# Transformer stack ending in a routed mixture of eight experts

A Trainium2 kernel in Tile, and a series of changes to it. Each change is traced through the code, then its result is given.

The kernel runs hybrid layers, pooling mix, feed-forward and sparse attention, then a mixture of experts. In `moe_layer` a main generator steps through E[0] to E[4] and a light generator through E[5] to E[7], each `NF` = 7 blocks long, interleaved by `rate`. Each step loads weights with `wload`, multiplies on TensorE into `mm` or `acc` PSUM banks, applies Silu on ScalarE and the gate product on VectorE, transposes in `mid`, and accumulates in `down`. Gathered tokens, PT matrices and hidden blocks live in pool `exp`, and selected loads borrow its slots through `K.spare`, keyed by load number. The framework derives semaphores from tile accesses, and a tag's tiles take their slots in code order.

## The inputs

The reference program's inputs, by name, type and shape:

~~~text
x: float32 [1, 256, 1024]
norm1_g: float32 [2, 1024]
w_in: float32 [2, 1024, 3600]
conv_w: float32 [2, 5, 1024]
gate_i_b: float32 [2, 8]
gate_f_b: float32 [2, 8]
head_norm_g: float32 [2, 512]
w_out: float32 [2, 1024, 1024]
norm2_g: float32 [2, 1024]
w_up: float32 [2, 1024, 4096]
w_down: float32 [2, 4096, 1024]
final_g: float32 [1024]
ln_g_2: float32 [2, 2, 1024]
ln_b_2: float32 [2, 2, 1024]
pool_w_2: float32 [1, 4, 256, 256]
pool_scale_2: float32 [1, 1024]
nsa_w_in_2: float32 [1, 1024, 2608]
nsa_pe_k_2: float32 [1, 32, 64]
nsa_w1_k_2: float32 [1, 2048, 128]
nsa_w2_k_2: float32 [1, 128, 64]
nsa_pe_v_2: float32 [1, 32, 64]
nsa_w1_v_2: float32 [1, 2048, 128]
nsa_w2_v_2: float32 [1, 128, 64]
nsa_w_out_2: float32 [1, 1024, 1024]
ffn_w_gu_2: float32 [1, 1024, 5632]
ffn_w_down_2: float32 [1, 2816, 1024]
moe_router_2: float32 [1, 1024, 8]
moe_w_gu_2: float32 [1, 8, 1024, 7168]
moe_w_down_2: float32 [1, 8, 3584, 1024]
~~~

## The kernel

This version passes the check below. Parts that the changes do not touch are left out, as marked.

~~~python
import math
from contextlib import ExitStack
import numpy as np
import concourse.bass as bass
import concourse.tile as tile
from concourse import mybir
from concourse.bass import ds
F32 = mybir.dt.float32
F32R = mybir.dt.float32r
BF16 = mybir.dt.bfloat16
I32 = mybir.dt.int32
AF = mybir.ActivationFunctionType
OP = mybir.AluOpType
AX = mybir.AxisListType
T, D = 256, 1024
KT = D // 128
ALPHA = 4.0 ** 0.25
NEG = -1.0e30
BIG = 3.0e38
POOL_W = (2, 4, 8, 16)
FE = 3584
FF2 = 2816
NE = 8
# ... lines 24 to 41 left out
def _consts():
# ... lines 43 to 63 left out
    A = np.zeros((4, T, T))
# ... lines 65 to 72 left out
    ccos, csin = np.tile(ccos, (1, 4)), np.tile(csin, (1, 4))
# ... lines 74 to 87 left out
    c4 = _pack([("su", su[:128, :128]), ("iota", np.tile(i[:128], (128, 1))),
                ("tri", np.tile(tri.reshape(1, 64), (128, 1))),
                ("first", np.tile([1000.0] + [0.0] * 7, (128, 1))),
                ("lim", np.array([[128.0, 192, 128, 256, 256, 64, 32, 256]])),
                ("i8", np.tile(np.arange(8), (128, 1))),
                ("i8p", np.tile(np.repeat(np.arange(8), 8), (128, 1)))])
# ... lines 94 to 97 left out
def wide(pool, n, size, dt=F32, **kw):
    return pool.tile([128, size // 4], dt, **kw)[:, :n]
def bc(ap, n):
    return ap[..., None].to_broadcast(list(ap.shape) + [n])
def wload(K, src, kt, n, cut=1):
    raw = K.spare.pop(K.loads)() if K.loads in K.spare else K.raw.tile([128, 2048], F32, name="raw", tag="raw")
# ... lines 104 to 111 left out
def wsplit(K, v, kt, n, perm=None, cut=1):
    nc = K.nc
    hi = K.hl.tile([128, 2048], F32R, name="whi", tag="whi")[:, :kt * n].rearrange("p (k n) -> p k n", k=kt)
    lo = K.hl.tile([128, 2048], F32R, name="wlo", tag="wlo")[:, :kt * n].rearrange("p (k n) -> p k n", k=kt)
# ... lines 116 to 129 left out
class Raw:
    def __init__(self, K, src, kt, n):
        self.per = min(kt, 2048 // n)
        self.parts = [wload(K, src[:, k:k + self.per, :], self.per, n) for k in range(0, kt, self.per)]
    def __call__(self, k, c0, c1):
        return self.parts[k // self.per][:, k % self.per, c0:c1]
class W:
    def __init__(self, K, src, kt, n, perm=None, per=None, cut=1):
# ... lines 138 to 140 left out
        for k0 in range(0, kt, per):
            q = min(per, kt - k0)
            self.parts.append(wsplit(K, wload(K, src[:, k0:k0 + q, :], q, n, cut), q, n, perm, cut))
    def __call__(self, k, c0, c1):
        hi, lo = self.parts[k // self.per]
        return hi[:, k % self.per, c0:c1], lo[:, k % self.per, c0:c1]
class Packed:
    def __init__(self, ap, per, k0=0, k1=None, n=slice(None)):
        self.ap, self.per, self.k0, self.n = ap, per, k0, n
    def __getitem__(self, at):
# ... lines 151 to 157 left out
def rows_kt(src):
    return src.rearrange("(k p) n -> p k n", p=128)
def mm3(nc, ps, l, r, start, stop):
    nc.tensor.matmul(ps, l[0], r[0], start=start, stop=False)
    nc.tensor.matmul(ps, l[0], r[1], start=False, stop=False)
    nc.tensor.matmul(ps, l[1], r[0], start=False, stop=stop)
def bank(K, tag):
    return K.ps.tile([128, 512], F32, name=tag, tag=tag, bufs=K.banks[tag])
def any_bank(K):
    K.flip = not K.flip
    return bank(K, "mm" if K.flip else "mx")
def evac_hl(K, dst_hi, dst_lo, ps):
    return (K.nc.scalar.activation(dst_hi, ps, AF.Copy),
            K.nc.vector.tensor_tensor(dst_lo, ps, dst_hi.bitcast(F32), op=OP.subtract))
def transpose_hl(K, xT, src, t, nk, k0=0):
    for q in range(0, nk, 4):
        n = min(4, nk - q)
# ... lines 175 to 180 left out
def inv_sqrt(K, out, in_):
    n = in_.shape[1]
    return K.nc.gpsimd.tensor_tensor(out, in_, K.mhalf[:in_.shape[0], 0:1].to_broadcast([in_.shape[0], n]), op=OP.pow)
def row_bc(K, pool, src, n, name=None, tag=None, tile=None):
    t = pool.tile([128, n], F32, name=name, tag=tag or name) if tile is None else tile
# ... lines 186 to 188 left out
def rms_factor(K, x, fill=None):
    nc = K.nc
    ss = K.xp.tile([128, 4], F32, name="ss", tag="ss", bufs=2)
    junk = K.xp.tile([128, 512], BF16, name="junk", tag="junk")
# ... lines 193 to 205 left out
def layer_norm(K, pool, x, g, b, out, fill=None, done=None, hold=()):
    nc = K.nc
    st = pool.tile([128, 16], F32, name="lnst", tag="lnst", bufs=2)
    mv = pool.tile([128, 4], F32, name="lnmv", tag="lnmv", bufs=2)
# ... lines 210 to 224 left out
    return last
def out_rows(K, wo, yT, k0, nk, x, scale=None, ws=None, tiles=(0, 1)):
    ws = ws or [W(K, wo[:, q:q + 2, :], 2, 1024) for q in range(k0, k0 + nk, 2)]
    for t in tiles:
# ... lines 229 to 237 left out
class Halves:
    def __init__(self, pool, name):
        self.h = [pool.tile([128, KT // 2, 2, T], F32R, name=f"{name}{q}", tag=f"{name}{q}") for q in range(2)]
# ... lines 241 to 246 left out
def new_xT(pool, name="xT"):
    return Halves(pool, name)
def tok(xT, k, t):
    return xT[:, k, 0, t * 128:(t + 1) * 128], xT[:, k, 1, t * 128:(t + 1) * 128]
def chan(xT, k):
    return xT[:, k, 0, :], xT[:, k, 1, :]
def gemm_cm(K, ps, w, c0, m, xT, nk=KT):
    for k in range(nk):
        mm3(K.nc, ps, w(k, c0, c0 + m), chan(xT, k), k == 0, k == nk - 1)
def gemm_tm(K, ps, w, c0, n, xT, t, nk=KT, k0=0, first=True, last=True):
    for k in range(nk):
        mm3(K.nc, ps, tok(xT, k0 + k, t), w(k, c0, c0 + n), first and k == 0, last and k == nk - 1)
def residual(K, x, acc, t, scale):
    def fill(h):
        o = x[:, t, h * 512:(h + 1) * 512]
        K.nc.vector.scalar_tensor_tensor(o, o, scale, acc[t][h], op0=OP.mult, op1=OP.add)
    return fill
def acc_banks(K):
    return [[bank(K, "acc") for _ in range(2)] for _ in range(2)]
def down_chunk(K, acc, w, hT, nk, first, last, tiles=(0, 1)):
    for t in tiles:
        for h in range(2):
            gemm_tm(K, acc[t][h], w, h * 512, 512, hT, t, nk=nk, first=first, last=last)
def rope_cm(K, pool, ps, cos, sin, perm, out, name="rp", scale=1.0, tag="mm"):
    nc = K.nc
    n = ps.shape[1]
    if tag is None:
        sw = pool.tile([128, n], F32, name=name + "r", tag=name + "r", bufs=2)
        for q in range(4):
            nc.scalar.activation(sw[32 * q:32 * q + 32], ps[32 * (q ^ 1):32 * (q ^ 1) + 32], AF.Copy, scale=scale)
        nc.vector.scalar_tensor_tensor(out, ps, scale, cos, op0=OP.mult, op1=OP.mult)
        nc.vector.tensor_tensor(sw, sw, sin, op=OP.mult)
        nc.vector.tensor_tensor(out, out, sw, op=OP.add)
        return
    raw = pool.tile([128, n], F32, name=name + "r", tag=name + "r", bufs=2)
    nc.scalar.activation(raw, ps, AF.Copy, scale=scale)
    sw = bank(K, tag)[:, :n]
    nc.tensor.matmul(sw, perm, raw, start=True, stop=True)
    tmp = pool.tile([128, n], F32, name=name + "t", tag=name + "t", bufs=1)
    nc.vector.tensor_tensor(tmp, sw, sin, op=OP.mult)
    nc.vector.tensor_tensor(out, raw, cos, op=OP.mult)
    nc.vector.tensor_tensor(out, out, tmp, op=OP.add)
def softmax_rows(K, pool, s, mask, out, lsum):
    nc = K.nc
    mn = pool.tile([128, 1], F32, name="mn", bufs=4)
    nc.vector.tensor_tensor_reduce(out, s, mask, 1.0, BIG, op0=OP.add, op1=OP.min, accum_out=mn)
    nc.scalar.activation(out, out, AF.Exp, bias=mn, scale=-1.0, accum_out=lsum)
def dilated_half(K, pool, cst, qT, kT, v, yT, hq):
    nc = K.nc
    yA = pool.tile([128, 2, 256], F32, name="yA", tag="hm", bufs=2)
    lsum = pool.tile([128, 2, 4], F32, name="lsum", bufs=2)
    lc = cst("lc")
    po = bank(K, "mx").rearrange("p (t h d) -> p t h d", t=2, h=4)
    for hh in range(4):
        h = hq * 4 + hh
        pb = 64 * (h % 2)
        ps = bank(K, "acc")
        pt = ps.rearrange("p (j i) -> p j i", j=2)
        pT = pool.tile([128, 2, 256], F32, name="pT", bufs=2)
        sm = pool.tile([128, 2, 256], F32, name="sm", bufs=2)
        for t in range(2):
            s = ps[:, t * 256:(t + 1) * 256]
            nc.tensor.matmul(s, qT[pb:pb + 64, h // 2, t * 128:(t + 1) * 128], kT[pb:pb + 64, h // 2, :],
                             start=True, stop=True)
            softmax_rows(K, pool, s, lc[:, t * 256:(t + 1) * 256], sm[:, t, :], lsum[:, t, hh:hh + 1])
        for t in range(2):
            for j in range(2):
                nc.tensor.transpose(pt[:, j, t * 128:(t + 1) * 128], sm[:, t, j * 128:(j + 1) * 128], K.ident)
        if hh % 2:
            nc.vector.tensor_copy(pT, pt)
        else:
            nc.scalar.activation(pT, pt, AF.Copy)
        for t in range(2):
            for j in range(2):
                nc.tensor.matmul(po[:, t, hh, :], pT[:, j, t * 128:(t + 1) * 128],
                                 v[:, j, h * 64:(h + 1) * 64], start=j == 0, stop=j == 1)
    nc.vector.reciprocal(lsum, lsum)
    for t in range(2):
        nc.vector.tensor_tensor(yA[:, t, :].rearrange("p (h d) -> p h d", h=4), po[:, t], bc(lsum[:, t, :], 64),
                                op=OP.mult)
    rows_T(K, yT, [yA[:, t, :] for t in range(2)], 2, 4 + 2 * hq)
def rows_T(K, yT, src, nk, k0, tiles=(0, 1)):
    ps = bank(K, "mx")[:, :nk * 256].rearrange("p (k i) -> p k i", k=nk)
    for k in range(nk):
# ... lines 331 to 334 left out
def conv_silu(K, pool, ps, taps, out):
    nc = K.nc
    y = pool.tile([128, 256], F32, name="cy", tag="rpr", bufs=2)
# ... lines 338 to 344 left out
    e = pool.tile([128, 256], F32, name="ce", bufs=2)
    nc.scalar.activation(e, y, AF.Tanh)
    nc.vector.scalar_tensor_tensor(out, e, 1.0, y, op0=OP.add, op1=OP.mult)
def gate_rows(K, pool, cst, gT, S):
# ... lines 349 to 352 left out
    ga = pool.tile([128, 4, 256], F32, name="ga", tag="qa")
    gb = pool.tile([128, 4, 256], F32, name="gb", tag="qb")
    gm = pool.tile([36, 256], F32, name="gm")
# ... lines 356 to 358 left out
    R = lambda q: gm if q == M else (ga if q < 4 else gb)[:36, q % 4, :]
# ... lines 360 to 385 left out
    col = pool.tile([128, 2, 2, 36], F32, name="gcol", bufs=1)
    nc.vector.tensor_copy(col, pt)
    S.col, S.M = col, R(M)
def mlstm_head(K, pool, cst, qT, kT, v1, gs, S, yT, h):
# ... lines 390 to 399 left out
    w = pool.tile([128, 6, 128], F32, name="mw", tag="mw", bufs=2)
# ... lines 401 to 413 left out
    hm = pool.tile([128, 2, 2, 128], F32, name="hm", tag="hm", bufs=2)
    ss = pool.tile([128, 3, 2], F32, name="mss", bufs=2)
    for t in range(2):
        po = bank(K, "acc")[:, :258].rearrange("p (d c) -> p d c", d=2)
        for d in range(2):
            if t == d:
                nc.tensor.matmul(po[:, d, :], wd[:, d, t], v1[:, t, h, :], start=True, stop=True)
            else:
                nc.tensor.matmul(po[:, d, :], wo[:, d], v1[:, d, h, :], start=True, stop=False)
                nc.tensor.matmul(po[:, d, :], wd[:, d, t], v1[:, t, h, :], start=False, stop=True)
        dn = pool.tile([128, 2], F32, name="dn", bufs=4)
        en = S.col[:, 1, t, :].rearrange("p (d c) -> p d c", c=4)[:, 0:9:8, h]
        nc.vector.scalar_tensor_tensor(dn, po[:, :, 128], -1.0, en, op0=OP.mult, op1=OP.max)
        nc.vector.tensor_tensor(dn, po[:, :, 128], dn, op=OP.max)
        nc.vector.reciprocal(dn, dn)
        o = hm[:, 0, t, :]
        nc.scalar.activation(o, po[:, 0, 0:128], AF.Copy, scale=dn[:, 0:1])
        nc.vector.scalar_tensor_tensor(o, po[:, 1, 0:128], dn[:, 1:2], o, op0=OP.mult, op1=OP.add)
        nc.scalar.activation(hm[:, 1, t, :], o, AF.Square, accum_out=ss[:, 0, t:t + 1])
    nc.vector.tensor_scalar(ss[:, 1, :], ss[:, 0, :], 4.0 / 128, 4e-6, op0=OP.mult, op1=OP.add)
# ... lines 434 to 439 left out
def first_weights(K, A, L):
    return W(K, rows_kt(A["w_in"][L])[:, :, 1024:1536], KT, 512, per=2 if L == 0 else None)
def hybrid_layer(K, x, L, A, cst, prm, n2g, gbias, rs, wv, late, pool2, ahead):
    nc = K.nc
    w_in = rows_kt(A["w_in"][L])
    with ExitStack() as es:
        pool = es.enter_context(K.tc.tile_pool(name=f"hy{L}", reuse_waits="tile", bufs=1))
        xn = pool.tile([128, 2, D], F32, name="xn", tag="xn")
        yT = new_xT(pool, name="yT")
        v1 = pool.tile([128, 2, 4, 129], F32, name="v1")
# ... lines 450 to 470 left out
        gT = pool.tile([16, 256], F32, name="gT")
        nc.scalar.activation(gT, ps, AF.Identity, bias=gbias[:, L:L + 1])
        S = Ctx()
        gate_rows(K, pool, cst, gT, S)
        K.hold = []
        gs = pool.tile([128, 2, 512], F32, name="gs", tag="gs")
        hg = row_bc(K, pool, A["head_norm_g"][L], 512, "hg")
        def gate_out(t, ps):
            nc.scalar.activation(gs[:, t, :], ps, AF.Tanh, scale=0.5)
            nc.vector.scalar_tensor_tensor(gs[:, t, :], gs[:, t, :], 1.0, hg, op0=OP.add, op1=OP.mult)
        mqk = pool.tile([128, 2, 4, 256], F32, name="mqk", tag="xn")
# ... lines 482 to 489 left out
        def head(h):
            mlstm_head(K, pool, cst, mqk[0], mqk[1], v1, gs, S, yT, h)
        wo = rows_kt(A["w_out"][L])
        av = pool.tile([128, 2, 512], F32, name="av")
        qk = [pool.tile([128, 4, 256], F32, name=nm, tag=tg) for nm, tg in (("aqT", "qa"), ("akT", "qb"))]
# ... lines 495 to 502 left out
        def attend(hq):
            dilated_half(K, pool, cst, qk[0], qk[1], av, yT, hq)
# ... lines 505 to 519 left out
    junk = pool.tile([128, D], F32, name="sq")
    relu = lambda: pool.tile([128, 512], F32, name="relu", bufs=2)
# ... lines 522 to 542 left out
    NF = 8
    def up(f):
        w = w0 if f == 0 else W(K, wu[:, :, f * 512:(f + 1) * 512], KT, 512)
        K.hold = K.hold if f == 0 else []
        hT = pool.tile([128, 4, 2, T], F32R, name="hT", bufs=2)
# ... lines 548 to 557 left out
    def down(f, hT, *t):
        w = W(K, wd[:, f * 4:f * 4 + 4, :], 4, 1024)
        return lambda *t: down_chunk(K, acc, w, hT, 4, f == 0, f == NF - 1, t)
# ... lines 561 to 568 left out
        def fill(h):
            o = x[:, t, h * 512:(h + 1) * 512]
            nc.vector.scalar_tensor_tensor(o, acc[t][h], r2[:, 2, t:t + 1], o, op0=OP.mult, op1=OP.add)
# ... lines 572 to 574 left out
def pool_ahead(K, A, pool):
    nc = K.nc
    P = Ctx()
# ... lines 578 to 584 left out
    pc = pool.tile([128, C2.shape[1]], F32, name="poolc")
# ... lines 586 to 590 left out
def pool_mix(K, x, rs, P, pool):
# ... lines 592 to 594 left out
    x0 = pool.tile([128, 2, D], F32, name="x0")
# ... lines 596 to 612 left out
        def fill(h):
            o = x0[:, t, h * 512:(h + 1) * 512]
            nc.vector.scalar_tensor_tensor(o, o, ALPHA, pg[h], op0=OP.mult, op1=OP.add)
# ... lines 616 to 618 left out
def ffn_layer(K, x, A, hold):
    nc = K.nc
    with ExitStack() as es:
        pool = es.enter_context(K.tc.tile_pool(name="ffn", reuse_waits="tile", bufs=1))
# ... lines 623 to 637 left out
        NF = FF2 // 256
        def first():
            hT = pool.tile([128, 2, 2, T], F32R, name="hT", bufs=3)
            sg = pool.tile([128, 512], F32, name="sg", bufs=2)
# ... lines 642 to 649 left out
        def up(f):
            w1 = W(K, wg[:, :, f * 256:(f + 1) * 256], KT, 256)
            w2 = W(K, wg[:, :, FF2 + f * 256:FF2 + (f + 1) * 256], KT, 256)
            hT = pool.tile([128, 2, 2, T], F32R, name="hT", bufs=3)
# ... lines 654 to 657 left out
            sg = pool.tile([128, 512], F32, name="sg", bufs=2)
# ... lines 659 to 664 left out
        def down(f, hT):
            w = W(K, wd[:, f * 2:f * 2 + 2, :], 2, 1024)
            return lambda *t: down_chunk(K, acc, w, hT, 2, f == 0, f == NF - 1, t)
# ... lines 668 to 682 left out
def causal_group(K, pool, diag, q, k, v, po, tiles):
    nc = K.nc
    ls = pool.tile([128, 2, 4], F32, name="nls", bufs=4)
    c0, c1 = 128 * tiles[0], 384 if tiles[-1] else 128
    for i in range(4):
        ps = pt = bank(K, "acc")
        sm = pool.tile([128, 384], F32, name="nsm", bufs=3)
        pT = pool.tile([128, 384], F32, name="npT", bufs=2)
# ... lines 691 to 707 left out
def gated(K, pool, yg, po, r, first, tiles=(0, 1)):
# ... lines 709 to 713 left out
    tmp = pool.tile([128, 2, 4, 64], F32, name="ntmp", bufs=2)[:, s]
    K.nc.vector.tensor_tensor(tmp, po, bc(r, 64), op=OP.mult)
    K.nc.vector.tensor_tensor(yg, yg, tmp, op=OP.add)
def compressed_pair(K, pool, cst, qT, gp, kcb, vcb, gcol, yg, first):
# ... lines 718 to 723 left out
    sc = pool.tile([128, 2, 8, 32], F32, name="sc", bufs=1)
    cv = cst("cv").rearrange("p (t n) -> p t n", t=2)[:, :, None, :].to_broadcast([128, 2, 8, 32])
    nc.vector.tensor_tensor(sc, ps.rearrange("p t a i n -> p t (a i) n"), cv, op=OP.add)
    mx = pool.tile([128, 3, 2, 8], F32, name="cmx", bufs=2)
# ... lines 728 to 735 left out
    pcT = pool.tile([128, 512], F32, name="pcT", tag="kcr", bufs=1)
# ... lines 737 to 748 left out
def nsa_layer(K, x, A, route):
    nc = K.nc
    with ExitStack() as es:
        pool = es.enter_context(K.tc.tile_pool(name="nsa", reuse_waits="tile", bufs=1))
        qT = pool.tile([128, 2, 4, 256], F32, name="qT")
        yg = [pool.tile([128, 2, 4, 64], F32, name=f"yg{g}") for g in range(4)]
        lg, lb = (pool.tile([128, D], F32, name=n) for n in ("lng", "lnb"))
        vv = [pool.tile([128, 2, 4, 64], F32, name=f"vv{n}") for n in range(2)]
        ct = pool.tile([128, C3.shape[1]], F32, name="c3")
        cst = lambda n: ct[:O3[n][1], O3[n][0]:O3[n][0] + O3[n][2]]
        small = wide(pool, 160, 640 + 128, name="small")
        yTs = [pool.tile([128, 2, 2, T], F32R, name=f"yT{n}") for n in range(2)]
# ... lines 761 to 774 left out
        kT = [pool.tile([128, 2, 256], F32, name=f"kT{n}") for n in range(2)]
        gc = pool.tile([128, 2, 48], F32, name="gc")
        gcol = gc.rearrange("p t (h b) -> p t h b", b=3)
        kcb = pool.tile([128, 2, 2, 32], F32, name="kcb")
        vcb = pool.tile([128, 4, 4, 64], F32, name="vcb")
# ... lines 780 to 784 left out
        def gates():
# ... lines 786 to 788 left out
            gt = pool.tile([128, 2, 256], F32, name="gt", tag="kcr", bufs=1)[:48, 0, :]
# ... lines 790 to 802 left out
        def hidden(n):
# ... lines 804 to 807 left out
            rb = pool.tile([128, 2, 256], F32, name="kcr", tag="kcr", bufs=1)
# ... lines 809 to 812 left out
            blk = pool.tile([128, 16, 4, 15], F32, name="blk", bufs=1)
# ... lines 814 to 828 left out
            h = pool.tile([128, 60], F32, name=f"hid{n}")
            e = pool.tile([128, 60], F32, name="hide", bufs=2)
            hr = pool.tile([128, 60], F32, name="hidr", bufs=2)
# ... lines 832 to 835 left out
        def compressed():
            nc.gpsimd.memset(kcb, 0.0)
            nc.gpsimd.memset(vcb, 0.0)
            w2d = pool.tile([128, 2, 64], F32, name="w2d")
# ... lines 840 to 843 left out
            kc = pool.tile([128, 60], F32, name="kc")
# ... lines 845 to 896 left out
        S = Route(K, A) if route else None
# ... lines 898 to 903 left out
    def __init__(self, tile):
        self.tile, self.at = tile, 0
# ... lines 906 to 913 left out
class Route:
    def __init__(self, K, A):
        nc = K.nc
        self.K, self.off, n = K, {}, C4.shape[1]
        self.sc = sc = Scratch(K.xTp.tile([128, KT * T], F32, name="route", tag="xT0"))
        self.xT = K.xTp.tile([128, KT, T], F32, name="rxT", tag="xT1")
# ... lines 920 to 923 left out
        onsu = K.xp.tile([128, 256], F32R, name="onsu", tag="junk")
# ... lines 925 to 929 left out
        self.msk = K.xp.tile([128, 2, 8], F32R, name="msk", tag="msk")
# ... lines 931 to 958 left out
    def place(self, t):
        K, nc, Q, m = self.K, self.K.nc, self.Q, self.msk
        pr = bank(K, "acc")[:, :8]
        if t:
            nc.tensor.matmul(pr, self.on, m[:, 0, :], start=True, stop=False)
        ranked = nc.tensor.matmul(pr, self.su, m[:, t, :], start=t == 0, stop=True)
        nc.vector.tensor_tensor(Q[:, 2 + t, :], pr, self.off[t], op=OP.add)
        if t:
            pl = bank(K, "acc")[:, :8]
            for q in range(2):
                nc.tensor.matmul(pl, self.on, m[:, q, :], start=q == 0, stop=q == 1)
            nc.vector.tensor_copy(Q[:, 1, :], pl)
        return ranked
def route_order(K, pool, S):
# ... lines 973 to 1003 left out
    R = wide(pool, 48, 192 + 64, name="R").rearrange("p (a b) -> p a b", a=6)
# ... lines 1005 to 1007 left out
    ri = pool.tile([1, 17], I32, name="ri")
# ... lines 1009 to 1013 left out
    cw = pool.tile([128, 8, 2, 2], F32R, name="cw")
# ... lines 1015 to 1018 left out
class Tile:
    def __init__(self, s0, kind):
        self.s0, self.kind = s0, kind
        self.m = {"f": 128, "h": 64, "s": 64, "q": 32}[kind]
        self.full = kind in "sq"
        self.xg, self.P, self.sb, self.sg, self.hT = None, None, False, {}, {}
    def take(self, o):
        self.xg, self.PT, self.cs = o.xg, o.PT, o.cs
def buffer(K, pool, name, i, shape, dt, bufs):
    b = K.boxes.get(name)
    return b[i % len(b)] if b else pool.tile(shape, dt, name=name, bufs=bufs)
def select(K, pool, R, p, tl, tiles=(0, 1)):
    nc = K.nc
    if tl.P is None:
        tl.P = pool.tile([128, 2, 128], F32, name="P", bufs=2)
        tl.Pr = pool.tile([128, 2, 128], F32R, name="Pr", bufs=2)
    m = tl.m
    src = K.iota[:, None, :m].to_broadcast([128, 128 // m, m])
    for t in tiles:
        K.last = nc.vector.tensor_scalar(tl.P[:, t, :].rearrange("p (a b) -> p a b", b=m), src, float(tl.s0),
                                R[:, 2 + t, p:p + 1], op0=OP.add, op1=OP.is_equal)
    if 1 in tiles:
        K.last = nc.vector.tensor_copy(tl.Pr, tl.P)
def gather(K, pool, x, R, cw, p, tl, n):
    gather_x(K, pool, x, R, p, tl, n)
    gather_w(K, pool, cw, p, tl, n)
def gather_x(K, pool, x, R, p, tl, n, between=None):
    half = tl.kind == "h"
    dbl = 2 if n == 0 else 1
    nc = K.nc
    m = tl.m
    xg = buffer(K, pool, f"xg{n}", 0, *([[128, KT, m], F32] if tl.full else [[128, KT, m // 64, 128], F32R]), dbl)
    if between is None:
        if tl.P is None:
            select(K, pool, R, p, tl)
        steps = [(k, t) for k in range(KT) for t in range(2)]
    else:
        select(K, pool, R, p, tl, [0])
        K.hold_at[K.loads + 2] = [K.last]
        steps = [(k, t) for t in range(2) for k in range(KT)]
    ps = {}
    hold = []
    for k, t in steps:
        if between is not None and (k, t) == (4, 0):
            hold = [between()]
            select(K, pool, R, p, tl, [1])
        if t == 0 and k % 4 == 0:
            ps[k] = bank(K, "mm")[:, :4 * m].rearrange("p (a b) -> p a b", a=4)
        k0 = k - k % 4
        with behind(K, hold):
            nc.tensor.matmul(ps[k0][:, k % 4, :], x[:, t, k * 128:(k + 1) * 128], tl.P[:, t, :m],
                             start=t == 0 and (between is None or k % 4 == 0),
                             stop=t == 1 and (between is None or k % 4 == 3))
        if t == 0 or k % 4 < 3:
            continue
        if tl.full:
            nc.scalar.activation(xg[:, k0:k0 + 4, :], ps[k0], AF.Copy)
        elif half:
            evac_hl(K, xg[:, k0:k0 + 4, 0, 0:64], xg[:, k0:k0 + 4, 0, 64:128], ps[k0])
        else:
            evac_hl(K, xg[:, k0:k0 + 4, 0, :], xg[:, k0:k0 + 4, 1, :], ps[k0])
    tl.xg = xg
def gather_w(K, pool, cw, p, tl, n):
    nc = K.nc
    dbl = 2 if n == 0 else 1
    Pr = tl.Pr
    pp = bank(K, "mm")
    for t in range(2):
        nc.tensor.matmul(pp[:, t * 128:(t + 1) * 128], Pr[:, t, :], K.identr, start=True, stop=True)
    for t in range(2):
        nc.tensor.matmul(pp[:, 256:258], Pr[:, t, :], cw[:, p, t, :], start=t == 0, stop=t == 1)
    tl.PT = pool.tile([128, 256], F32R, name=f"PT{n}", bufs=dbl)
    K.flip8 = (K.flip8 + 1) % 8
    tl.cs = K.cs[:, K.flip8:K.flip8 + 1]
    nc.scalar.activation(tl.PT, pp[:, 0:256], AF.Copy)
    nc.vector.tensor_reduce(tl.cs, pp[:, 256:258], axis=AX.X, op=OP.add)
# ... lines 1095 to 1101 left out
def prod_full(K, tl, ps, c, x, w, start, stop):
    K.nc.tensor.matmul(ps[tl.m * c:tl.m * c + tl.m], x, w, start=start, stop=stop)
def fold(K, pool, a, ps, m=64):
    K.nc.scalar.activation(a, ps[64:128, :], AF.Copy)
    K.nc.vector.tensor_tensor(a, ps[0:64, :], a, op=OP.add)
    if m == 32:
        b = pool.tile([32, 512], F32, name="fq")
        K.nc.scalar.activation(b, a[32:64], AF.Copy)
        K.nc.vector.tensor_tensor(a[0:32], a[0:32], b, op=OP.add)
    return a[:m]
class Expert:
    def __init__(self, p, tiles):
        self.p, self.tiles = p, [Tile(*t) for t in tiles]
        self.static = 0 if p == 0 else None
        self.full = self.tiles[0].full
def run_experts(K, pool, A, x, R, ri, cw, y, experts, hook=None, last=False):
    nc = K.nc
    NF = FE // 512
    def begin(E):
        if E.static is None:
            with behind(K, K.line):
                e = nc.sync.value_load(ri[0:1, E.p:E.p + 1], min_val=0, max_val=NE - 1)
        else:
            e = E.static
        gu = A["moe_gu"][ds(e, 1)].rearrange("o c q p (k n) -> (o c) q p k n", k=4)
        E.gu = [Packed(gu[c], 4) for c in range(2 * NF)]
        E.dn = Packed(A["moe_dn"][ds(e, 1)].rearrange("o b p (k n) -> (o b) p k n", k=2), 2)
        for n, tl in enumerate(E.tiles):
            tl.n, tl.g = (f"l{E.p}", "l") if tl.full else (n, n)
        enter(E, 0)
    def enter(E, n):
        if E.tiles[n].xg is None:
            gather(K, pool, x, R, cw, E.p, E.tiles[n], E.tiles[n].n)
    def up1(E, f):
        w = (Raw if E.full else W)(K, E.gu[f], KT, 512)
        for tl in E.tiles:
            ps = bank(K, "mm")
            for k in range(KT):
                if tl.full:
                    G = 128 // tl.m
                    prod_full(K, tl, ps, k % G, tl.xg[:, k], w(k, 0, 512), k < G, k >= KT - G)
                else:
                    prod(K, tl, ps, tl.xg[:, k], w(k, 0, 512), k == 0, k == KT - 1)
            a = buffer(K, pool, f"sg{tl.g}", E.p * NF + f, [128, 512], F32, 2)
            nc.scalar.activation(a[:tl.m], fold(K, pool, a[:64], ps, tl.m) if tl.m < 128 else ps, AF.Silu)
            tl.sg[f] = a
    def up2(E, f):
        w = (Raw if E.full else W)(K, E.gu[NF + f], KT, 512)
        for tl in E.tiles:
            ps = bank(K, "mm")
            for k in range(KT):
                if tl.full:
                    G = 128 // tl.m
                    prod_full(K, tl, ps, k % G, tl.xg[:, k], w(k, 0, 512), k < G, k >= KT - G)
                else:
                    prod(K, tl, ps, tl.xg[:, k], w(k, 0, 512), k == 0, k == KT - 1)
            m = tl.m
            u = ps if m == 128 else fold(K, pool, pool.tile([64, 512], F32, name="fu"), ps, m)
            nc.vector.tensor_tensor(tl.sg[f][:m], u, tl.sg[f][:m], op=OP.mult)
    def mid(E, f):
        for tl in E.tiles:
            sg = tl.sg[f]
            m = tl.m
            h = buffer(K, pool, f"hT{tl.g}", E.p * NF + f,
                       *([[128, 4, m], F32] if tl.full else [[128, 4, m // 64, 128], F32R]), 2)
            pt = bank(K, "mm")[:, :4 * m].rearrange("p (a b) -> p a b", a=4)
            for j in range(4):
                nc.tensor.transpose(pt[:, j, :], sg[:m, j * 128:(j + 1) * 128], K.ident[:m, :m])
            if tl.full:
                nc.vector.tensor_copy(h, pt)
            elif m == 64:
                evac_hl(K, h[:, :, 0, 0:64], h[:, :, 0, 64:128], pt)
            else:
                evac_hl(K, h[:, :, 0, :], h[:, :, 1, :], pt)
            tl.hT[f] = h
    def down(E, f):
        w = (Raw if E.full else W)(K, E.dn[:, f * 4:f * 4 + 4, :], 4, 1024)
        for tl in E.tiles:
            if tl.full:
                if f == 0:
                    tl.acc = [bank(K, "acc") for _ in range(2)]
                for k in range(4):
                    for h in range(2):
                        if tl.m == 32:
                            prod_full(K, tl, tl.acc[h], 2 * (k % 2) + (h ^ (k // 2)), tl.hT[f][:, k],
                                      w(k, h * 512, (h + 1) * 512), f == 0, f == NF - 1)
                        else:
                            prod_full(K, tl, tl.acc[h], h ^ (k % 2), tl.hT[f][:, k],
                                      w(k, h * 512, (h + 1) * 512), f == 0 and k < 2, f == NF - 1 and k >= 2)
                continue
            if tl.sb:
                if f == 0:
                    a = buffer(K, pool, "sacc", 0, [128, D], F32, 1)
                    tl.acc = [a[:, 0:512], a[:, 512:1024]]
                for h in range(2):
                    ps = bank(K, "mm")
                    for k in range(4):
                        prod(K, tl, ps, tl.hT[f][:, k], w(k, h * 512, (h + 1) * 512), k == 0, k == 3)
                    if f == 0:
                        nc.vector.tensor_copy(tl.acc[h], ps)
                    else:
                        nc.vector.tensor_tensor(tl.acc[h], ps, tl.acc[h], op=OP.add)
                continue
            if f == 0:
                tl.acc = [bank(K, "acc") for _ in range(2)]
            for k in range(4):
                for h in range(2):
                    prod(K, tl, tl.acc[h], tl.hT[f][:, k], w(k, h * 512, (h + 1) * 512),
                         f == 0 and k == 0, f == NF - 1 and k == 3)
# ... lines 1211 to 1218 left out
    def weigh(tl, halves=(0, 1)):
        if K.weighed is not None and K.weighed[0] is not tl:
            K.weighed[1]()
        K.weighed = tl, lambda: combine(tl, halves)
        a, b = K.ye
        for h in halves:
            o = slice(h * 512, (h + 1) * 512)
            nc.scalar.activation(a[:, o], tl.acc[h], AF.Copy, scale=tl.cs)
            nc.vector.scalar_tensor_tensor(b[:, o], tl.acc[h], tl.cs, a[:, o].bitcast(F32),
                                           op0=OP.mult, op1=OP.subtract)
        tl.y = a, b
    def combine(tl, halves=(0, 1)):
        if K.weighed is None or K.weighed[0] is not tl:
            return
        K.weighed = None
        a, b = tl.y
        for t in range(2):
            for h in halves:
                o = slice(h * 512, (h + 1) * 512)
                ps = bank(K, "mm")
                nc.tensor.matmul(ps, tl.PT[:, t * 128:(t + 1) * 128], a[:, o], start=True, stop=False)
                nc.tensor.matmul(ps, tl.PT[:, t * 128:(t + 1) * 128], b[:, o], start=False, stop=True)
                nc.vector.tensor_tensor(y[:, t, o], ps, y[:, t, o], op=OP.add)
    def settle():
        if late:
            combine(late.pop(0))
        if late:
            weigh(late[0])
    steps = [(E, f) for E in experts for f in range(NF)]
    late, begun = [], set()
    N = len(steps)
    for i in range(N + 2):
        for E, f in steps[i:i + 3]:
            if id(E) not in begun:
                begun.add(id(E))
                begin(E)
        if i < N:
            E, f = steps[i]
            if f == 0:
                for n in range(1, len(E.tiles)):
                    enter(E, n)
            up1(E, f)
            yield E, f
        if hook is not None:
            hook(i)
        if 1 <= i <= N:
            mid(*steps[i - 1])
        settle()
        if i < N:
            up2(E, f)
            yield E, f
        if i >= 2:
            E, f = steps[i - 2]
            if last and i == N + 1:
                finish(E, f)
                break
            down(E, f)
            if f == NF - 1:
                while late:
                    settle()
                late = list(E.tiles)
                weigh(late[0])
            yield E, f
    while late:
        settle()
def moe_layer(K, x, A, out, ps1, S):
    nc = K.nc
    with ExitStack() as es:
        pool = es.enter_context(K.tc.tile_pool(name="moe", reuse_waits="tile", bufs=1))
        K.cs, K.flip8 = pool.tile([128, 8], F32, name="cs"), 0
        K.identr = pool.tile([128, 128], F32R, name="identr")
        K.iota = pool.tile([128, 128], F32, name="iota")
        F0, F1 = (0, "f"), (128, "f")
        H = lambda s0: (s0, "h")
        NF = FE // 512
        with K.tc.tile_pool(name="exp", reuse_waits="tile", bufs=1) as ep:
            ps1.close()
            K.ps = es.enter_context(K.tc.tile_pool(name="psx", reuse_waits="tile", bufs=1,
                                                   space=bass.MemoryType.PSUM))
            K.banks = {"mm": 4, "acc": 4}
            spare = [("xg0", 2), ("more", 1), ("box0", 1), ("box1", 1), ("box2", 1)]
            for q in range(44):
                for n in range(q > 0, 5 if q < 2 else 2):
                    K.spare[K.loads + 7 + 9 * q + n] = lambda n=n: ep.tile(
                        [128, 2048], F32, name=f"spare{n}", tag=spare[n][0], bufs=spare[n][1])
            nc.vector.tensor_copy(K.iota, S.cst("iota"))
            E = [Expert(p, t) for p, t in enumerate(([F0], [F0, H(128)], [F0], [F0], [F0], [(0, "s")], [(0, "q")], [(0, "q")]))]
            gather_x(K, ep, x, S.Q, 0, E[0].tiles[0], 0, lambda: S.place(1))
            K.hold_at[K.loads + 3] = [K.last]
            R, ri, cw = route_order(K, pool, S)
            nc.vector.tensor_copy(K.identr, K.ident)
            gather_w(K, ep, cw, 0, E[0].tiles[0], 0)
            y = K.xTp.tile([128, 2, D], F32, name="y", tag="xT0")
            ye = K.xTp.tile([128, 2, D], F32R, name="ye", tag="xT1")
            K.ye, K.weighed = (ye[:, 0], ye[:, 1]), None
            for t in range(2):
                nc.vector.tensor_scalar(y[:, t, :], x[:, t, :], ALPHA, None, op0=OP.mult)
            go = lambda *a: run_experts(K, ep, A, x, R, ri, cw, y, *a)
            E[1].tiles[1].sb = True
            ahead = [(1, 0), (1, 1), (5, 0), (6, 0), (7, 0)]
            def boxes():
                b = [ep.tile([128, 2048], t, name=f"box{n}", tag=f"box{n}") for n, t in enumerate((F32R, F32, F32))]
                g = [b[1][:, c:c + 512] for c in range(0, 2048, 512)]
                K.boxes["xg1"] = [b[0][:, 0:1024].rearrange("p (k o m) -> p k o m", o=1, m=128)]
                K.boxes["hT1"] = [b[0][:, c:c + 512].rearrange("p (k o m) -> p k o m", o=1, m=128) for c in (1024, 1536)]
                K.boxes["sg1"], K.boxes["sgl"], K.boxes["sacc"] = g[0:2], g[2:4], [b[2][:, 0:1024]]
                for p, c, m in ((5, 1024, 64), (6, 1536, 32), (7, 1792, 32)):
                    K.boxes[f"xgl{p}"] = [b[2][:, c:c + KT * m].rearrange("p (k m) -> p k m", m=m)]
            def hook(i):
                if i == 4:
                    boxes()
                if 3 <= i < len(ahead) + 3:
                    p, n = ahead[i - 3]
                    select(K, ep, R, p, E[p].tiles[n])
                if 4 <= i < len(ahead) + 4:
                    p, n = ahead[i - 4]
                    gather(K, ep, x, R, cw, p, E[p].tiles[n], f"l{p}" if p > 1 else n)
            light, done, due = go([E[5], E[6], E[7]]), 0, 0.0
            rate = (0.4, 1.35, 0.45, 0.45, 0.45)
            for q, (e, f) in enumerate(go([E[q] for q in (0, 1, 2, 3, 4)], hook, True)):
                if E[5].tiles[0].xg is not None:
                    due += rate[e.p]
                while done < int(due) and next(light, None):
                    done += 1
            for _ in light:
                pass
            over = nc.values_load(ri[0:1, 16:17], min_val=0, max_val=1)
            with K.tc.If(over > 0):
                K.line = []
                rest = ((0, F1), (1, H(192)), (2, F1), (3, H(128)), (5, H(64)), (6, H(32)), (7, H(32)))
                for _ in go([Expert(p, [t]) for p, t in rest]):
                    pass
        with K.tc.tile_pool(name="fin", reuse_waits="tile", bufs=1) as fp:
            g = row_bc(K, fp, A["ln_g_2"][1, 1], D, "lng")
            b = row_bc(K, fp, A["ln_b_2"][1, 1], D, "lnb")
            o = fp.tile([128, 2, D], F32, name="o")
            hold = []
            for t in range(2):
                def store(h):
                    c = slice(h * 512, (h + 1) * 512)
                    nc.sync.dma_start(out[0, t * 128:(t + 1) * 128, c], o[:, t, c])
                hold = [layer_norm(K, fp, y[:, t, :], g, b, o[:, t, :], None, store, hold)]
def build(tc, A, out, stage=None):
    nc = tc.nc
    K = Ctx()
    K.lo = nc.vector
    K.tc, K.nc, K.hold, K.hold_at, K.spare, K.loads, K.line, K.boxes = tc, nc, [], {}, {}, 0, [], {}
    with ExitStack() as es:
        K.cons = es.enter_context(tc.tile_pool(name="cons", reuse_waits="tile", bufs=1))
        K.xp = es.enter_context(tc.tile_pool(name="xp", reuse_waits="tile", bufs=1))
        K.raw = es.enter_context(tc.tile_pool(name="raw", reuse_waits="tile", bufs=5))
        K.hl = es.enter_context(tc.tile_pool(name="hl", reuse_waits="tile", bufs=4))
        dense = es.enter_context(ExitStack())
        K.xTp = dense.enter_context(tc.tile_pool(name="xT", reuse_waits="tile", bufs=1))
        K.banks, K.flip = {"mm": 2, "mx": 2, "acc": 4}, False
        K.ident = K.cons.tile([128, 128], F32, name="ident")
        nc.scalar.dma_start(K.ident, A["ident"])
        half = K.cons.tile([128, 4], F32, name="mhalf")
        K.mhalf = half[:, 0:1]
        nc.vector.memset(K.mhalf, -0.5)
        nc.scalar.activation(half[:, 1:2], K.mhalf, AF.Square)
        ps1 = es.enter_context(ExitStack())
        K.ps = ps1.enter_context(tc.tile_pool(name="ps", reuse_waits="tile", bufs=4, space=bass.MemoryType.PSUM))
        x = K.xp.tile([128, 2, D], F32, name="x", tag="x")
# ... lines 1383 to 1387 left out
        with ExitStack() as ms:
            mlp = lambda: ms.enter_context(tc.tile_pool(name="mlp", reuse_waits="tile", bufs=1))
            if stage in (None, "hyb"):
                cp = ms.enter_context(tc.tile_pool(name="c1", reuse_waits="tile", bufs=1))
                ct = cp.tile([128, C1.shape[1]], F32, name="c1")
                cst = lambda n: (sel if n in O0 else ct)[:(O0 | O1)[n][1], (O0 | O1)[n][0]:(O0 | O1)[n][0] + (O0 | O1)[n][2]]
                prm = K.cons.tile([128, 80], F32, name="prm")
                sel = K.cons.tile([128, 72], F32, name="sel")
                n2g = K.cons.tile([128, 16], F32, name="n2g")
                gb = half[:16, 2:4]
                def consts():
                    nc.sync.dma_start(gb, A["gate_b"])
                    nc.sync.dma_start(prm, A["conv"])
                    nc.sync.dma_start(sel, A["c0"])
                    nc.sync.dma_start(ct, A["c1"])
                    nc.sync.dma_start(n2g, A["n2g"])
                    nc.vector.tensor_scalar(prm, prm, 0.5, None, op0=OP.mult)
                with ExitStack() as m0:
                    rs, wv = hybrid_layer(K, x, 0, A, cst, prm, n2g, gb, rs, None, consts,
                                          lambda: m0.enter_context(tc.tile_pool(name="mlp0", reuse_waits="tile", bufs=1)),
                                          lambda pool: first_weights(K, A, 1) if stage is None else None)
                if stage is None:
                    pools = []
                    mlp1 = lambda: pools.append(mlp()) or pools[0]
                    rs, ahead = hybrid_layer(K, x, 1, A, cst, prm, n2g, gb, rs, wv, lambda: None, mlp1,
                                             lambda pool: pool_ahead(K, A, pool))
                    scaled = pool_mix(K, x, rs, ahead, pools[0])
            elif stage == "pool":
                pool = mlp()
# ... lines 1417 to 1419 left out
        S = None
        if stage in (None, "nsa"):
            x, S = nsa_layer(K, x, A, stage is None)
        if stage in (None, "moe"):
            if S is None:
                S = Route(K, A)
# ... lines 1426 to 1430 left out
_INS = ["x", "norm1_g", "w_in", "head_norm_g", "w_out", "w_up", "w_down", "final_g",
        "ln_g_2", "ln_b_2", "pool_w_2", "pool_scale_2", "nsa_w_in_2", "nsa_w1_k_2", "nsa_w2_k_2",
        "nsa_w1_v_2", "nsa_w2_v_2", "nsa_w_out_2", "ffn_w_gu_2", "ffn_w_down_2"]
def arrays_of(inputs):
    f = lambda a: np.ascontiguousarray(np.asarray(a))
    a = {n: f(inputs[n]) for n in _INS}
    a["conv"] = f(np.asarray(inputs["conv_w"]).reshape(2 * 5 * 8, 128).T)
    a["n2g"] = f(np.asarray(inputs["norm2_g"]).reshape(16, 128).T)
    a["gate_b"] = f(np.concatenate([np.asarray(inputs["gate_i_b"]), np.asarray(inputs["gate_f_b"])], 1).T)
    a["nsa_small"] = f(np.concatenate([np.asarray(inputs[f"nsa_w2_{s}_2"])[0] for s in "kv"]
                                      + [np.asarray(inputs[f"nsa_pe_{s}_2"])[0].reshape(16, 128).T for s in "kv"], 1))
    a["moe_gu"] = f(np.asarray(inputs["moe_w_gu_2"])[0].reshape(NE, 2, 4, 128, 14, 512)
                    .transpose(0, 4, 1, 3, 2, 5).reshape(NE, 14, 2, 128, 2048))
    a["moe_dn"] = f(np.asarray(inputs["moe_w_down_2"])[0].reshape(NE, 14, 2, 128, 1024)
                    .transpose(0, 1, 3, 2, 4).reshape(NE, 14, 128, 2048))
    a["router"] = f(np.asarray(inputs["moe_router_2"])[0].reshape(8, 128, 8).transpose(1, 0, 2))
    a["ident"], a["c0"], a["c1"], a["c2"], a["c3"], a["c4"] = IDENT, C0, C1, C2, C3, C4
    return a
def kernel(**inputs):
    import concourse.bacc as bacc
    from concourse.bass_utils import run_bass_kernel_spmd
    nc = bacc.Bacc("TRN2", target_bir_lowering=False, num_devices=1)
    arrays, A = {}, {}
    for name, a in arrays_of(inputs).items():
        arrays[f"in_{name}_dram"] = a
        A[name] = nc.dram_tensor(f"in_{name}_dram", a.shape, mybir.dt.from_np(a.dtype), kind="ExternalInput").ap()
    out = nc.dram_tensor("out_0_dram", (1, T, D), F32, kind="ExternalOutput").ap()
    with tile.TileContext(nc, schedule_with_timeline_sim=True) as tc:
        build(tc, A, out)
    r = run_bass_kernel_spmd(nc, [arrays], core_ids=[0])
    return r.results[0]["out_0_dram"]
~~~

## The check

Each version is built for the chip and then run in the instruction-level simulator with its race detector on. The run must end, and the outputs must be finite and agree with the reference within bounds. A version can fail by a data race (a PSUM bank conflict among them), a semaphore race, a deadlock, NaN or inf, wrong values, a read of memory that it has not written, or a refusal by the build. The simulator fills memory that was never written with NaN and refuses most reads of bytes that still belong to an earlier tile. Tile gives a tile its slot at its first write; tiles of one tag take their slots in the order in which the code first writes them, while other ready work may be reordered; a deadlock over slots is found when the kernel is built.

## Change 1, to the kernel above

~~~diff
--- before.py
+++ after.py
@@ -1298,7 +1298,7 @@
             K.banks = {"mm": 4, "acc": 4}
             spare = [("xg0", 2), ("more", 1), ("box0", 1), ("box1", 1), ("box2", 1)]
             for q in range(44):
-                for n in range(q > 0, 5 if q < 2 else 2):
+                for n in range(q > 0, (5, 4)[q] if q < 2 else 2):
                     K.spare[K.loads + 7 + 9 * q + n] = lambda n=n: ep.tile(
                         [128, 2048], F32, name=f"spare{n}", tag=spare[n][0], bufs=spare[n][1])
             nc.vector.tensor_copy(K.iota, S.cst("iota"))
@@ -1315,16 +1315,35 @@
                 nc.vector.tensor_scalar(y[:, t, :], x[:, t, :], ALPHA, None, op0=OP.mult)
             go = lambda *a: run_experts(K, ep, A, x, R, ri, cw, y, *a)
             E[1].tiles[1].sb = True
-            ahead = [(1, 0), (1, 1), (5, 0), (6, 0), (7, 0)]
+            ahead = [(1, 0), (1, 1)]
+            slots = {6: 0, 7: 32, 5: 64}
+            def few():
+                b = ep.tile([128, 2048], F32, name="box2", tag="box2")
+                xg = b[:, 0:1024].rearrange("p (k m) -> p k m", m=128)
+                K.boxes["sgl"] = [b[:, c:c + 512] for c in (1024, 1536)]
+                P = ep.tile([128, 2, 128], F32, name="P", bufs=2)
+                for p, c in slots.items():
+                    tl = E[p].tiles[0]
+                    select(K, ep, R, p, tl)
+                    for t in range(2):
+                        nc.vector.tensor_copy(P[:, t, c:c + tl.m], tl.P[:, t, :tl.m])
+                    gather_w(K, ep, cw, p, tl, f"l{p}")
+                    tl.xg = xg[:, :, c:c + tl.m]
+                for k0 in range(0, KT, 4):
+                    ps = bank(K, "mm").rearrange("p (a b) -> p a b", a=4)
+                    for k in range(k0, k0 + 4):
+                        for t in range(2):
+                            nc.tensor.matmul(ps[:, k % 4, :], x[:, t, k * 128:(k + 1) * 128], P[:, t, :],
+                                             start=t == 0, stop=t == 1)
+                    nc.scalar.activation(xg[:, k0:k0 + 4, :], ps, AF.Copy)
             def boxes():
-                b = [ep.tile([128, 2048], t, name=f"box{n}", tag=f"box{n}") for n, t in enumerate((F32R, F32, F32))]
-                g = [b[1][:, c:c + 512] for c in range(0, 2048, 512)]
+                b = [ep.tile([128, 2048], t, name=f"box{n}", tag=f"box{n}") for n, t in enumerate((F32R, F32))]
                 K.boxes["xg1"] = [b[0][:, 0:1024].rearrange("p (k o m) -> p k o m", o=1, m=128)]
                 K.boxes["hT1"] = [b[0][:, c:c + 512].rearrange("p (k o m) -> p k o m", o=1, m=128) for c in (1024, 1536)]
-                K.boxes["sg1"], K.boxes["sgl"], K.boxes["sacc"] = g[0:2], g[2:4], [b[2][:, 0:1024]]
-                for p, c, m in ((5, 1024, 64), (6, 1536, 32), (7, 1792, 32)):
-                    K.boxes[f"xgl{p}"] = [b[2][:, c:c + KT * m].rearrange("p (k m) -> p k m", m=m)]
+                K.boxes["sg1"], K.boxes["sacc"] = [b[1][:, c:c + 512] for c in (0, 512)], [b[1][:, 1024:2048]]
             def hook(i):
+                if i == 2:
+                    few()
                 if i == 4:
                     boxes()
                 if 3 <= i < len(ahead) + 3:
@@ -1332,10 +1351,10 @@
                     select(K, ep, R, p, E[p].tiles[n])
                 if 4 <= i < len(ahead) + 4:
                     p, n = ahead[i - 4]
-                    gather(K, ep, x, R, cw, p, E[p].tiles[n], f"l{p}" if p > 1 else n)
-            light, done, due = go([E[5], E[6], E[7]]), 0, 0.0
-            rate = (0.4, 1.35, 0.45, 0.45, 0.45)
-            for q, (e, f) in enumerate(go([E[q] for q in (0, 1, 2, 3, 4)], hook, True)):
+                    gather(K, ep, x, R, cw, p, E[p].tiles[n], n)
+            light, done, due = go([E[6], E[7], E[5]]), 0, 0.0
+            rate = (0.4, 1.4, 0.48, 0.48, 0.48)
+            for e, f in go([E[q] for q in (0, 1, 2, 3, 4)], hook, True):
                 if E[5].tiles[0].xg is not None:
                     due += rate[e.p]
                 while done < int(due) and next(light, None):
~~~

The change gathers tokens for E[6], E[7] and E[5] together in few() at hook step 2, moves their sgl buffers into box2, drops one spare box2 load, and reorders and repaces the light experts. Two things are to be checked: whether every spare load using box2 is first written before few() writes it, and whether adjacent steps in the light order use different sgl buffers.

The spare keys are `K.loads + 7 + 9 * q + n`. With `(5, 4)[q]` the only load left on tag `box2` has q = 0 and n = 4, which is load 11. A 2048-column tile holds half a block, so up1, up2 and down take two loads each. Steps 0 and 1 take loads 0 to 7, and up1 of step 2 takes 8 and 9. `hook(2)` then runs `few()`, and only the following up2 takes 10 and 11.

So `few()` writes its box2 first. The tag has one slot, held until the last light read of `xg` and `sgl`. Load 11 waits for it, and its `whi` precedes those of loads 14 and 15, so up1 of E[0], f = 3 cannot open its `mm` bank. The first light step is coded after that up1 (three yields of 0.4), and its `mm` bank follows in the same tag. No light step runs, and box2 is never freed.

The index `E.p * NF + f` is 55 for E[7], f = 6 and 35 for E[5], f = 0. Both are odd, so E[5]'s Silu overwrites rows that `mid` still reads. That second fault concerns values; the slot circle already stops the build.

Verdict: it deadlocks.

Result: the version deadlocked.

~~~text
DeadlockException: Deadlock detected!
Tile spare4_10108 (needed by I-10109, InstDMACopy from kernel.py::109) is waiting for a slot of tag 'box2' of pool 'exp' (bufs=1); all of that tag's slots are held by box2_10027.
Tile P_12173 (needed by I-12175, InstTensorScalarPtr from kernel.py::1038) is waiting for a slot of tag 'P' (without tag= or offset=, a tile's tag is its name) of pool 'exp' (bufs=2); all of that tag's slots are held by P_10245, P_10393.
If the tiles on a line above must be live at the same time, raise bufs= for their tag or give some of them another tag.
  line 1477, in kernel: with tile.TileContext(nc, schedule_with_timeline_sim=True) as tc:
~~~

## Change 2, to the kernel above

~~~diff
--- before.py
+++ after.py
@@ -286,9 +286,12 @@
     nc.vector.tensor_tensor(tmp, sw, sin, op=OP.mult)
     nc.vector.tensor_tensor(out, raw, cos, op=OP.mult)
     nc.vector.tensor_tensor(out, out, tmp, op=OP.add)
+def small(K, c0, size, n):
+    c = K.small_at[c0] = (K.small_at.get(c0, 0) + n) % size
+    return K.small[:, c0 + c:c0 + c + n]
 def softmax_rows(K, pool, s, mask, out, lsum):
     nc = K.nc
-    mn = pool.tile([128, 1], F32, name="mn", bufs=4)
+    mn = small(K, 0, 8, 1)
     nc.vector.tensor_tensor_reduce(out, s, mask, 1.0, BIG, op0=OP.add, op1=OP.min, accum_out=mn)
     nc.scalar.activation(out, out, AF.Exp, bias=mn, scale=-1.0, accum_out=lsum)
 def dilated_half(K, pool, cst, qT, kT, v, yT, hq):
@@ -421,7 +424,7 @@
             else:
                 nc.tensor.matmul(po[:, d, :], wo[:, d], v1[:, d, h, :], start=True, stop=False)
                 nc.tensor.matmul(po[:, d, :], wd[:, d, t], v1[:, t, h, :], start=False, stop=True)
-        dn = pool.tile([128, 2], F32, name="dn", bufs=4)
+        dn = small(K, 8, 8, 2)
         en = S.col[:, 1, t, :].rearrange("p (d c) -> p d c", c=4)[:, 0:9:8, h]
         nc.vector.scalar_tensor_tensor(dn, po[:, :, 128], -1.0, en, op0=OP.mult, op1=OP.max)
         nc.vector.tensor_tensor(dn, po[:, :, 128], dn, op=OP.max)
@@ -1132,8 +1135,20 @@
     def enter(E, n):
         if E.tiles[n].xg is None:
             gather(K, pool, x, R, cw, E.p, E.tiles[n], E.tiles[n].n)
+    def load(kind, E, f):
+        B = Raw if E.full else W
+        return B(K, E.gu[f + NF * kind], KT, 512) if kind < 2 else B(K, E.dn[:, f * 4:f * 4 + 4, :], 4, 1024)
+    def take(kind, E, f):
+        got.append((kind, E, f))
+        if (kind, E, f) not in blocks:
+            blocks[kind, E, f] = load(kind, E, f)
+        return blocks.pop((kind, E, f))
+    def ahead():
+        n = order.index(got[-1]) + 1
+        if n < len(order) and not order[n][1].full:
+            blocks[order[n]] = load(*order[n])
     def up1(E, f):
-        w = (Raw if E.full else W)(K, E.gu[f], KT, 512)
+        w = take(0, E, f)
         for tl in E.tiles:
             ps = bank(K, "mm")
             for k in range(KT):
@@ -1146,7 +1161,7 @@
             nc.scalar.activation(a[:tl.m], fold(K, pool, a[:64], ps, tl.m) if tl.m < 128 else ps, AF.Silu)
             tl.sg[f] = a
     def up2(E, f):
-        w = (Raw if E.full else W)(K, E.gu[NF + f], KT, 512)
+        w = take(1, E, f)
         for tl in E.tiles:
             ps = bank(K, "mm")
             for k in range(KT):
@@ -1175,7 +1190,7 @@
                 evac_hl(K, h[:, :, 0, :], h[:, :, 1, :], pt)
             tl.hT[f] = h
     def down(E, f):
-        w = (Raw if E.full else W)(K, E.dn[:, f * 4:f * 4 + 4, :], 4, 1024)
+        w = take(2, E, f)
         for tl in E.tiles:
             if tl.full:
                 if f == 0:
@@ -1245,8 +1260,10 @@
         if late:
             weigh(late[0])
     steps = [(E, f) for E in experts for f in range(NF)]
-    late, begun = [], set()
+    late, begun, blocks, got = [], set(), {}, []
     N = len(steps)
+    order = [(kind, *steps[i - (kind == 2) * 2]) for i in range(N + 2) for kind in range(3)
+             if (i < N if kind < 2 else i >= 2 and not (last and i == N + 1))]
     for i in range(N + 2):
         for E, f in steps[i:i + 3]:
             if id(E) not in begun:
@@ -1258,6 +1275,7 @@
                 for n in range(1, len(E.tiles)):
                     enter(E, n)
             up1(E, f)
+            ahead()
             yield E, f
         if hook is not None:
             hook(i)
@@ -1266,6 +1284,7 @@
         settle()
         if i < N:
             up2(E, f)
+            ahead()
             yield E, f
         if i >= 2:
             E, f = steps[i - 2]
@@ -1278,6 +1297,7 @@
                     settle()
                 late = list(E.tiles)
                 weigh(late[0])
+            ahead()
             yield E, f
     while late:
         settle()
@@ -1332,10 +1352,10 @@
                     select(K, ep, R, p, E[p].tiles[n])
                 if 4 <= i < len(ahead) + 4:
                     p, n = ahead[i - 4]
-                    gather(K, ep, x, R, cw, p, E[p].tiles[n], f"l{p}" if p > 1 else n)
-            light, done, due = go([E[5], E[6], E[7]]), 0, 0.0
-            rate = (0.4, 1.35, 0.45, 0.45, 0.45)
-            for q, (e, f) in enumerate(go([E[q] for q in (0, 1, 2, 3, 4)], hook, True)):
+                    gather(K, ep, x, R, cw, p, E[p].tiles[n], n)
+            light, done, due = go([E[6], E[7], E[5]]), 0, 0.0
+            rate = (0.4, 1.4, 0.48, 0.48, 0.48)
+            for e, f in go([E[q] for q in (0, 1, 2, 3, 4)], hook, True):
                 if E[5].tiles[0].xg is not None:
                     due += rate[e.p]
                 while done < int(due) and next(light, None):
@@ -1366,13 +1386,14 @@
     with ExitStack() as es:
         K.cons = es.enter_context(tc.tile_pool(name="cons", reuse_waits="tile", bufs=1))
         K.xp = es.enter_context(tc.tile_pool(name="xp", reuse_waits="tile", bufs=1))
-        K.raw = es.enter_context(tc.tile_pool(name="raw", reuse_waits="tile", bufs=5))
+        K.raw = es.enter_context(tc.tile_pool(name="raw", reuse_waits="tile", bufs=7))
         K.hl = es.enter_context(tc.tile_pool(name="hl", reuse_waits="tile", bufs=4))
         dense = es.enter_context(ExitStack())
         K.xTp = dense.enter_context(tc.tile_pool(name="xT", reuse_waits="tile", bufs=1))
         K.banks, K.flip = {"mm": 2, "mx": 2, "acc": 4}, False
         K.ident = K.cons.tile([128, 128], F32, name="ident")
         nc.scalar.dma_start(K.ident, A["ident"])
+        K.small, K.small_at = K.cons.tile([128, 16], F32, name="small"), {}
         half = K.cons.tile([128, 4], F32, name="mhalf")
         K.mhalf = half[:, 0:1]
         nc.vector.memset(K.mhalf, -0.5)
@@ -1449,7 +1470,7 @@
 def kernel(**inputs):
     import concourse.bacc as bacc
     from concourse.bass_utils import run_bass_kernel_spmd
-    nc = bacc.Bacc("TRN2", target_bir_lowering=False, num_devices=1)
+    nc = bacc.Bacc("TRN2", target_bir_lowering=False, num_devices=1, dynamic_dma_scratch_size=256)
     arrays, A = {}, {}
     for name, a in arrays_of(inputs).items():
         arrays[f"in_{name}_dram"] = a
~~~

The change loads weight blocks ahead, keeps mn and dn in K.small, enlarges raw, shrinks the DMA scratch, reorders the light experts, and gathers them under tile number n. Two things are to be checked: whether the two xg0 slots come free for the E[5], E[6] and E[7] gathers without waiting on work queued behind them, and whether adjacent light steps use different sgl buffers.

`gather(K, ep, x, R, cw, p, E[p].tiles[n], n)` passes 0 for E[5], E[6] and E[7], so they use tags `xg0` and `PT0`, two slots each. At `hook(6)` E[0] and E[1] hold both pairs. E[5]'s gather occupies three of four `mm` banks, and up2(E[0], 6) runs through the fourth. That ends E[0]'s use of its xg, so E[5] takes the slot and frees two banks. Its `pp` bank stays: `tl.PT` needs a PT0 slot, and E[0]'s PT is read by `combine` after down(E[0], 6).

`hook(7)` gathers E[6]. Its two `ps` banks wait for xg0, held by E[1] and by E[5], the last light expert; its `pp` waits for PT0. All four banks are taken. Next in code, mid(E[0], 6) needs an `mm` bank; without it there is no down(E[0], 6), no `combine` and no free PT0. E[1]'s last up2 needs a still later bank. The circle is closed.

The sgl indices are 55 for E[7], f = 6 and 35 for E[5], f = 0, both odd, so up1 overwrites what `mid` reads next. This value fault needs a run; the build stops first.

Verdict: it deadlocks.

Result: the version deadlocked.

~~~text
DeadlockException: Deadlock detected!
Tile PT0_10533 (needed by I-10534, InstActivation from kernel.py::1096) is waiting for a slot of tag 'PT0' (without tag= or offset=, a tile's tag is its name) of pool 'exp' (bufs=2); all of that tag's slots are held by PT0_10213, PT0_9708.
Tile xg0_10758 (needed by I-10768, InstActivation from kernel.py::1078) is waiting for a slot of tag 'xg0' (without tag= or offset=, a tile's tag is its name) of pool 'exp' (bufs=2); all of that tag's slots are held by xg0_10185, xg0_10507.
Tile mm_10788 (needed by I-10789, InstMatmult from kernel.py::1184) is waiting for a slot of tag 'mm' (without tag= or offset=, a tile's tag is its name) of pool 'psx' (bufs=4); all of that tag's slots are held by mm_10528, mm_10759, mm_10769, mm_10779.
[cut]
~~~

## Change 3, to the kernel above

~~~diff
--- before.py
+++ after.py
@@ -1336,7 +1336,7 @@
             light, done, due = go([E[5], E[6], E[7]]), 0, 0.0
             rate = (0.4, 1.35, 0.45, 0.45, 0.45)
             for q, (e, f) in enumerate(go([E[q] for q in (0, 1, 2, 3, 4)], hook, True)):
-                if E[5].tiles[0].xg is not None:
+                if q >= 3 * (len(ahead) + 1):
                     due += rate[e.p]
                 while done < int(due) and next(light, None):
                     done += 1
~~~

The change starts the light experts' pacing from a count of the main generator's yields, q, instead of from E[5].tiles[0].xg being set. Two things are to be checked: whether the hook has gathered each light expert's xg before the light generator first needs it, and whether the shifted interleaving keeps a valid order of use for the acc banks and K.ye.

Steps 0 and 1 yield twice and later steps three times, so step 6 yields q = 16, 17 and 18. `3 * (len(ahead) + 1)` is 18. E[5] is gathered in `hook(6)`, after q = 16; E[6] in `hook(7)`, after q = 19; E[7] in `hook(8)`, after q = 22. The first light step runs at q = 19, where `due` is 1.75. begin(E[6]) belongs to light step 14, because light iterations 0 to 4 yield 13 times; at q = 22 `due` is 4.85. Each light `enter` therefore finds its xg set.

There are four `acc` banks. Each generator takes two in `down` at f = 0, and `weigh`, called right after its `down` at f = 6, reads them last (E[4] ends in `finish` and has no successor in the merge). Its next expert's `down` is coded later, so any merge holds at most 2 + 2; E[1]'s second tile accumulates in `sacc`. Each up1, up2 and down uses up its loads and `mm` banks before yielding.

For `K.ye`, `weigh` first runs the pending `K.weighed[1]()` of another tile, and `combine` returns when `K.weighed` names a different one. Every pair is read before it is overwritten.

Verdict: it passes the check.

Result: the version passed the check.

## Change 4, to the kernel above

~~~diff
--- before.py
+++ after.py
@@ -1315,16 +1315,35 @@
                 nc.vector.tensor_scalar(y[:, t, :], x[:, t, :], ALPHA, None, op0=OP.mult)
             go = lambda *a: run_experts(K, ep, A, x, R, ri, cw, y, *a)
             E[1].tiles[1].sb = True
-            ahead = [(1, 0), (1, 1), (5, 0), (6, 0), (7, 0)]
+            ahead = [(1, 0), (1, 1)]
+            slots = {6: 0, 7: 32, 5: 64}
+            def few():
+                b = ep.tile([128, 2048], F32, name="box2", tag="box2")
+                xg = b[:, 0:1024].rearrange("p (k m) -> p k m", m=128)
+                K.boxes["sgl"] = [b[:, c:c + 512] for c in (1024, 1536)]
+                P = b[:, 1536:1792].rearrange("p (t m) -> p t m", t=2)
+                for p, c in slots.items():
+                    tl = E[p].tiles[0]
+                    select(K, ep, R, p, tl)
+                    for t in range(2):
+                        nc.vector.tensor_copy(P[:, t, c:c + tl.m], tl.P[:, t, :tl.m])
+                    gather_w(K, ep, cw, p, tl, f"l{p}")
+                    tl.xg = xg[:, :, c:c + tl.m]
+                for k0 in range(0, KT, 4):
+                    ps = bank(K, "mm").rearrange("p (a b) -> p a b", a=4)
+                    for k in range(k0, k0 + 4):
+                        for t in range(2):
+                            nc.tensor.matmul(ps[:, k % 4, :], x[:, t, k * 128:(k + 1) * 128], P[:, t, :],
+                                             start=t == 0, stop=t == 1)
+                    nc.scalar.activation(xg[:, k0:k0 + 4, :], ps, AF.Copy)
             def boxes():
-                b = [ep.tile([128, 2048], t, name=f"box{n}", tag=f"box{n}") for n, t in enumerate((F32R, F32, F32))]
-                g = [b[1][:, c:c + 512] for c in range(0, 2048, 512)]
+                b = [ep.tile([128, 2048], t, name=f"box{n}", tag=f"box{n}") for n, t in enumerate((F32R, F32))]
                 K.boxes["xg1"] = [b[0][:, 0:1024].rearrange("p (k o m) -> p k o m", o=1, m=128)]
                 K.boxes["hT1"] = [b[0][:, c:c + 512].rearrange("p (k o m) -> p k o m", o=1, m=128) for c in (1024, 1536)]
-                K.boxes["sg1"], K.boxes["sgl"], K.boxes["sacc"] = g[0:2], g[2:4], [b[2][:, 0:1024]]
-                for p, c, m in ((5, 1024, 64), (6, 1536, 32), (7, 1792, 32)):
-                    K.boxes[f"xgl{p}"] = [b[2][:, c:c + KT * m].rearrange("p (k m) -> p k m", m=m)]
+                K.boxes["sg1"], K.boxes["sacc"] = [b[1][:, c:c + 512] for c in (0, 512)], [b[1][:, 1024:2048]]
             def hook(i):
+                if i == 3:
+                    few()
                 if i == 4:
                     boxes()
                 if 3 <= i < len(ahead) + 3:
~~~

The change gathers tokens for E[6], E[7] and E[5] together in few() at hook step 3, with xg, sgl and the joint P inside one box2 tile. Two things are to be checked: whether P is fully read before the sgl buffer covering its columns is written, and whether no spare load needs the box2 slot while few()'s tile is still in use.

P is `b[:, 1536:1792]`, and `sgl[1]` is columns 1536 to 2047 of the same tile. The copies fill P's columns 0 to 31, 32 to 63 and 64 to 127 for both t, and the 16 matmuls in `few()` are its only readers. The first write to `sgl[1]` is E[5], f = 0, index 35. It is coded after `few()`, and the framework orders a write behind earlier reads of the tile, so this place holds.

The spare loop still runs `5 if q < 2`, so q = 1, n = 4 gives tag `box2` to load 7 + 9 + 4 = 20. Each block takes two loads: steps 0 and 1 use 0 to 7, step 2 uses 8 to 13, and up1 of step 3 uses 14 and 15. `hook(3)` runs `few()`; then come 16 to 19, and up1 of step 4 takes 20.

box2 has one slot, kept by `few()`'s tile until the last light read. Load 20 waits for it, so up1 of E[0], f = 4 cannot open its `mm` bank. The first light step comes after that up1 (three yields of 0.4) and needs a later `mm` bank. Neither side can move.

Verdict: it deadlocks.

Result: the version deadlocked.

~~~text
DeadlockException: Deadlock detected!
Tile spare4_10303 (needed by I-10304, InstDMACopy from kernel.py::109) is waiting for a slot of tag 'box2' of pool 'exp' (bufs=1); all of that tag's slots are held by box2_10150.
Tile P_12084 (needed by I-12086, InstTensorScalarPtr from kernel.py::1038) is waiting for a slot of tag 'P' (without tag= or offset=, a tile's tag is its name) of pool 'exp' (bufs=2); all of that tag's slots are held by P_10216, P_10369.
If the tiles on a line above must be live at the same time, raise bufs= for their tag or give some of them another tag.
  line 1477, in kernel: with tile.TileContext(nc, schedule_with_timeline_sim=True) as tc:
~~~
